# A change to a kernel

A Trainium2 kernel in raw Bass. Each change is traced through the code before it is run; then its result is given, and at the end why.

## The inputs

From the reference program:

~~~python
D_MODEL = 2048
BATCH = 1
SEQ = 1024
DEPTH = 2
DEC_BATCH = 8
DEC_SEQ = 1
PAST_LEN = 8192
PAGE_SIZE = 128
N_A_LAYERS = DEPTH // 2
N_B_LAYERS = DEPTH - N_A_LAYERS
LRU_WIDTH = D_MODEL
LRU_BLOCKS = 8
LRU_BLOCK_W = LRU_WIDTH // LRU_BLOCKS
CONV_W = 4
LRU_C = 8.0
HEAD_DIM = 64
N_Q_HEADS = D_MODEL // HEAD_DIM
N_KV_HEADS = 8
GROUP = N_Q_HEADS // N_KV_HEADS
ATT_WIDTH = N_Q_HEADS * HEAD_DIM
KV_WIDTH = N_KV_HEADS * HEAD_DIM
WINDOW = 128
BLOCK = WINDOW
N_BUCKETS = 32
MAX_DISTANCE = 128
RMS_EPS = 1e-6
NEG_INF = -1e30
kernel_name = "yoco_rglru_swa_sink_decoder_step"
_drawn_inputs = setup_inputs
def setup_inputs(seed: int = 0) -> dict:
    key = jax.random.key(seed)
    ks = jax.random.split(key, 32)
    def nrm(k, shape, scale):
        return jax.random.normal(k, shape, jnp.float32) * scale
    win_rows = min(WINDOW, PAST_LEN)
    u = jax.random.uniform(ks[10], (N_A_LAYERS, LRU_WIDTH), jnp.float32, 0.9, 0.999)
    s = u ** (1.0 / LRU_C)
    a_lambda = jnp.log(s) - jnp.log1p(-s)
    return {
        "x_prompt": nrm(ks[0], (BATCH, SEQ, D_MODEL), 1.0),
        "x_sample": nrm(ks[1], (DEC_BATCH, DEC_SEQ, D_MODEL), 1.0),
        "state_conv": nrm(ks[2], (N_A_LAYERS, DEC_BATCH, CONV_W - 1, LRU_WIDTH), 1.0),
        "state_h": nrm(ks[3], (N_A_LAYERS, DEC_BATCH, LRU_WIDTH), 0.5),
        "cache_k": nrm(ks[4], (DEC_BATCH, win_rows, N_KV_HEADS, HEAD_DIM), 1.0),
        "cache_v": nrm(ks[5], (DEC_BATCH, win_rows, N_KV_HEADS, HEAD_DIM), 1.0),
        "a_norm_pre": 1.0 + nrm(ks[6], (N_A_LAYERS, D_MODEL), 0.05),
        "a_norm_post": 1.0 + nrm(ks[7], (N_A_LAYERS, D_MODEL), 0.05),
        "a_w_in": nrm(ks[8], (N_A_LAYERS, D_MODEL, 2 * LRU_WIDTH), D_MODEL ** -0.5),
        "a_conv_w": nrm(ks[9], (N_A_LAYERS, CONV_W, LRU_WIDTH), CONV_W ** -0.5),
        "a_conv_b": nrm(ks[11], (N_A_LAYERS, LRU_WIDTH), 0.02),
        "a_w_r": nrm(ks[12], (N_A_LAYERS, LRU_BLOCKS, LRU_BLOCK_W, LRU_BLOCK_W), LRU_BLOCK_W ** -0.5),
        "a_b_r": nrm(ks[13], (N_A_LAYERS, LRU_WIDTH), 0.02),
        "a_w_i": nrm(ks[14], (N_A_LAYERS, LRU_BLOCKS, LRU_BLOCK_W, LRU_BLOCK_W), LRU_BLOCK_W ** -0.5),
        "a_b_i": nrm(ks[15], (N_A_LAYERS, LRU_WIDTH), 0.02),
        "a_lambda": a_lambda,
        "a_w_out": nrm(ks[16], (N_A_LAYERS, LRU_WIDTH, D_MODEL), LRU_WIDTH ** -0.5),
        "kv_norm": 1.0 + nrm(ks[17], (D_MODEL,), 0.05),
        "w_kv": nrm(ks[18], (D_MODEL, 2 * KV_WIDTH), D_MODEL ** -0.5),
        "b_norm_pre": 1.0 + nrm(ks[19], (N_B_LAYERS, D_MODEL), 0.05),
        "b_norm_post": 1.0 + nrm(ks[20], (N_B_LAYERS, D_MODEL), 0.05),
        "b_w_qg": nrm(ks[21], (N_B_LAYERS, D_MODEL, 2 * ATT_WIDTH), D_MODEL ** -0.5),
        "b_sinks": nrm(ks[22], (N_B_LAYERS, N_Q_HEADS), 1.0),
        "b_w_out": nrm(ks[23], (N_B_LAYERS, ATT_WIDTH, D_MODEL), ATT_WIDTH ** -0.5),
        "rel_bias_table": nrm(ks[24], (N_BUCKETS, N_Q_HEADS), 0.5),
    }
def setup_inputs(seed=0):
    import zlib
    import numpy as np
    out = dict(_drawn_inputs(seed))
    spreads = {}
    factors = {'a_b_r': 8.0, 'a_b_i': 7.35, 'b_sinks': 7.483}
    for name, (base, spread) in spreads.items():
        noise = np.random.default_rng([zlib.crc32(name.encode()), seed]).standard_normal(out[name].shape)
        drawn = base * np.exp(spread * noise) if base else spread * noise
        out[name] = __import__('jax').numpy.asarray(drawn.astype(out[name].dtype))
    for name, factor in factors.items():
        out[name] = (out[name] * factor).astype(out[name].dtype)
    return out
~~~

## The kernel

This version passes the check below. Parts that the changes do not touch are left out, as marked.

~~~python
from contextlib import ExitStack
import concourse.bass as bass
import concourse.mybir as mybir
import numpy as np
F32 = mybir.dt.float32
F32R = mybir.dt.float32r
ALU = mybir.AluOpType
ACT = mybir.ActivationFunctionType
AXX = mybir.AxisListType.X
P = 128
D = 2048
SEQ = 1024
# ... lines 13 to 19 left out
BLK = 128
NBLK = SEQ // BLK
# ... lines 22 to 30 left out
BW = 3 * BLK
# ... lines 32 to 39 left out
def bucket_one_hot():
# ... lines 41 to 47 left out
    for j in range(BLK, 2 * BLK):
        row[b[2 * BLK - 1 - j], j] = 1.0
# ... lines 50 to 55 left out
def program(nc, t, ctx):
    def sb(name, shape, dt=F32, where=ctx):
        return where.enter_context(nc.sbuf_tensor(name, shape, dt))
# ... lines 59 to 67 left out
    bias_blk = dram("bias_blk", (NH, BLK, 2 * BLK))
# ... lines 69 to 102 left out
    sxs = sb("sxs", [P, 2, 16], where=z)
    spt = sb("spt", [P, 4, KT], where=z)
    z.close()
    z = ExitStack()
    u = sb("u", [P, 4 + NT], where=z)
    cv = sb("cv", [P, 2, NT], where=z)
    gs = sb("gs", [P, NT], where=z)
    h = sb("h", [P, 2, NT], where=z)
    rc = sb("rc", [P, 2, NT], where=z)
    g1 = u[:, 3:3 + NT]
    csp = sb("csp", [P, 2, 2, 2, TG], F32R, where=z)
    z.close()
    z = ExitStack()
    acc = sb("acc", [P, NT], where=z)
    stg = sb("stg", [P, 4, 2, NT], where=z)
    rows = sb("rows", [NOC, D], where=z)
    z.close()
    z = ExitStack()
    k1 = sb("k1", [P, NT], where=z)
    vn = sb("vn", [P, NBLK, 2, 2, HD], F32R, where=z)
    q = sb("q", [P, 2, NT], where=z)
    qa = sb("qa", [P, 4 * BLK], F32R, where=z)
    qb = sb("qb", [P, 4 * BLK], F32R, where=z)
    gb = sb("gb", [P, NT], where=z)
    bb = sb("bb", [P, 2, 2, 2 * BLK], where=z)
    pp = sb("pp", [P, 2, 2, 2 * BLK], where=z)
    pt = sb("pt", [P, 2, 2 * BLK], F32R, where=z)
    ptl = sb("ptl", [P, 2, 2 * BLK], F32R, where=z)
    kvo = sb("kvo", [P, 2, P], where=z)
    ol = sb("ol", [P, 2 * BLK], where=z)
    mx = sb("mx", [P, 6, 2], where=z)
    qz = sb("qz", [P, NB * 72], where=z)
    sbias = sb("sbias", [HD, P], where=z)
    sx = sb("sx", [HD, 6], where=z)
    z.close()
    fin = stg[:, 2:4].rearrange("p a b n -> p (a b n)")
    kcv = k1[:, 0:SEQ].rearrange("p (b n) -> p b n", n=P)
    kst = raw[:, 0:2].rearrange("p a b c -> p (a b) c")
    sp_, spT = kvo[0:HD, 0, :], kvo[:, 1, 0:HD]
    qzd = qz[:].rearrange("p (b s) -> p b s", s=72)
    ps = ctx.enter_context(nc.psum_tensor("ps", [P, 8, 512], F32))
    SETS = (0, 3)
    OC_BANKS = (2, 5, 6, 7)
    FIRST = [(c, kq) for pair in ((0, 1), (2,), (3,)) for c in ((1, 0, 2) if pair == (3,) else (0, 2, 1)) for kq in pair]
    FIRST_BANK = (0, 3, 6)
    FIRST_DONE = [max(n for n, (c, _) in enumerate(FIRST) if c == m) + 1 for m in range(3)]
    X0, X1 = 6, 7
    S = {n: sem(n) for n in (
        "held const_in par_in tab_in x_in0 x_in1 x_in2 x_in3 x_turned par_mm par_turned x_squared x_squared2 w_gain0 x_hi x_lo w_gain x_sum xt_out "
        "dve_step act_step bias_mm bias_sb bias_out blk_out root_in root_done diag diag_mm rstd_ready tab_ready raw0 "
# ... lines 153 to 159 stand in the diff
    RAW = [S[f"raw{i}"] for i in range(NQ)]
    G1_SLOTS = (2, 3, 2, 3)
    CREDIT = NQ
    Q_O1 = 16 * A_ITERS
    Q_O1B = Q_O1 + 64
    Q_B = Q_O1B + 64
    Q_O2 = Q_B + 160
    Q_O2B = Q_O2 + 64
    RAW_O1B = [n * A_ITERS + KT for n in (4, 4, 5, 5)]
    RAW_O2B = [n + KT + 10 * B_ITERS + KT for n in RAW_O1B]
    Q_END = Q_O2B + 64
    C_O1, C_B, C_O2 = Q_O1 // NQ, Q_B // NQ, Q_O2 // NQ
    W_O1 = A_SPLITS * A_ITERS
    W_O1B = W_O1 + 64
    W_B = W_O1B + 64
    W_O2 = W_B + 160
    W_O2B = W_O2 + 64
    RA, RB = 640, NT - 640
    HALF = RA // 2
    HEAD, TAIL = ((0, HALF), (HALF, HALF)), ((RA, RB),)
    A_COLS = tuple((g * TG, TG) for g in range(GROUPS))
    B_COLS = HEAD + TAIL
    X1_AT = [3 + n * 11 // KT for n in range(KT)]
    FIN_AT = [4 + n * 11 // KT for n in range(KT)]
    def grp(g):
        return slice(g * TG, (g + 1) * TG)
    def hold(eng, s, v):
        eng.wait_ge(s, v)
        eng.sem_inc(S["held"], 1)
    def chunk_done(eng, c):
        eng.wait_ge(S["w_used"], c * NQ + NQ + CREDIT)
    class Chain:
        def __init__(self, eng, s, base=0, per=0, i=0):
            self.eng, self.s, self.base, self.per, self.i, self.n = eng, s, base, per, i, 0
        def step(self, op):
            op.then_inc(self.s, 1)
            self.n += 1
        def wait(self):
            self.eng.wait_ge(self.s, self.i * self.per + (self.base + self.n))
        def link(self, op):
            self.step(op)
            self.wait()
        def end(self, iters=1):
            assert not self.per or self.n == self.per, self.n
            return self.base + (self.per * iters if self.per else self.n)
    w_in = t["a_w_in"][0].rearrange("(k p) n -> p k n", p=P)
    w_r = t["a_w_r"][0].rearrange("n (k p) c -> n p k c", p=P)
    w_i = t["a_w_i"][0].rearrange("n (k p) c -> n p k c", p=P)
    w_oa = t["a_w_out"][0].rearrange("(k p) n -> p k n", p=P)
    w_kv = t["w_kv"].rearrange("(k p) n -> p k n", p=P)
# ... lines 210 to 212 left out
    ATT_AT = [3, 4, 6, 8]
    Q_CHUNK, G_CHUNK = [2, 3, 5, 7], [4, 6, 8, 9]
    NBC = len(B_CHUNKS)
    block = ctx.enter_context(nc.Block())
    @block.sync
    def _(sp):
# ... lines 219 to 237 left out
        sp.dma_start(t["sample_conv"][0, :, 0:2, :], t["state_conv"][0, :, 1:3, :]).then_inc(S["state_out"], 16)
# ... lines 239 to 292 left out
        def group(i, first):
            for c, (what, j) in enumerate(B_CHUNKS):
# ... lines 295 to 298 left out
                if c == 5:
                    if not first:
                        sp.wait_ge(S["smp_dve"], i * 3 - 2)
                    for r0, n, j0 in ((1, P - 1, BLK), (0, 1, 2 * BLK - 1)):
# ... lines 303 to 337 left out
        sp.wait_ge(S["state_out"], 16 * 5)
# ... lines 339 to 345 left out
    def _(pool):
        pool.sem_inc(S["w_split"], CREDIT)
        pool.memset(ones[:], 1.0).then_inc(S["ones_ready"], 1)
        def split(slot, loads, free, count, gain, k0, also=None, gained=None, scaled=None):
# ... lines 350 to 356 left out
            hi, lo, w = wsp[:, slot, 0], wsp[:, slot, 1], raw[:, slot]
            if gain is None:
                pool.tensor_copy(hi, w).then_inc(S["w_hi"], 1)
                hold(pool, S["w_hi"], count)
                pool.tensor_tensor(lo, w, hi.bitcast(F32), ALU.subtract).then_inc(S["w_split"], 1)
# ... lines 362 to 370 left out
            pool.tensor_tensor(lo, w, hi.bitcast(F32), ALU.subtract).then_inc(S["w_split"], 1)
# ... lines 372 to 378 left out
        def block_splits(i, first):
            n = i * A_SPLITS
            for c in range(3):
                for j in range(NQ):
                    if first and c == 0:
                        first_gain(j)
                        hi, lo, w = wsp[:, j, 0], wsp[:, j, 1], raw[:, j]
                        pool.tensor_copy(hi, w).then_inc(S["w_hi"], 1)
                        hold(pool, S["w_hi"], j + 1)
                        pool.tensor_tensor(lo, w, hi.bitcast(F32), ALU.subtract).then_inc(S["w_split"], 1)
# ... lines 389 to 415 left out
        def group(i, chunks):
            for c in chunks:
                for j in range(NQ):
                    n = i * 40 + (c * NQ + j + 1)
                    hold(pool, RAW[j], (i * NBC + (c + 1 + loads[j])) * 16)
                    hi, lo, w = wsp[:, j, 0], wsp[:, j, 1], wland[:, j]
# ... lines 422 to 430 left out
                    pool.tensor_tensor(lo, w, hi.bitcast(F32), ALU.subtract).then_inc(S["w_split"], 1)
# ... lines 432 to 440 left out
    def _(pe):
# ... lines 442 to 481 left out
        def gemm(c, w0, which, ready, parts=None, slots=range(NQ), order=range(NQ),
# ... lines 483 to 489 left out
            for j in range(NQ):
# ... lines 491 to 494 left out
                if j == 0 and scored is not None:
# ... lines 496 to 498 left out
                    hold(pe, S["s_read"], scored)
# ... lines 500 to 589 left out
        out_chunk(3 + C_O1, 3 * NQ + W_O1, 1, HEAD)
        pe.wait_ge(S["oc_ready"], 1)
        pe.wait_ge(S["psum_read"], C_O1 + 5)
        for k in range(KT):
            op = pe.transpose(ps[0:NOC, OC_BANKS[k // 4], (k % 4) * P:(k % 4 + 1) * P], ocols[:, k, :], ident[:])
        op.then_inc(S["oc_turned"], 1)
        with pe.Fori(2, O_ITERS) as i:
            for m in range(2):
                out_chunk(i * 2 + m + C_O1, i * 8 + m * NQ + W_O1, m, HEAD)
        for m in range(KT):
            out_chunk(m + KT + C_O1, m * NQ + W_O1B, m % 2, TAIL)
            if m == 0:
                pe.wait_ge(S["oc_sb"], 1)
                range_sum(1, HEAD, X0)
            if m == KT - 2:
                range_sum(2, HEAD, X0)
        def opening():
            def products(j, groups):
                for k in range(QK):
                    for n, (wh, xh) in enumerate(((0, 0), (0, 1), (1, 0))):
                        for g in groups:
                            at, w = B_COLS[g]
                            op = pe.matmul(ps[:, g, 0:w], wsp[:, j, wh, k, :], xsp[:, j * QK + k, xh, at:at + w],
                                           start=(j == 0 and k == 0 and n == 0), stop=(j == NQ - 1 and k == QK - 1 and n == 2))
                return op
            pe.wait_ge(S["psum_read"], C_B + 1)
            pe.wait_ge(S["x1_lo"], KT)
            for j in range(NQ):
                pe.wait_ge(S["w_split"], W_B + j + 1 + CREDIT)
                products(j, (0, 1))
                if j == 0:
                    range_sum(3, TAIL, 3)
            for j in range(NQ):
                for k in range(j * QK, j * QK + QK):
                    pe.wait_ge(S["x1_sq"], KT + k + 1)
                    pe.matmul(ps[:, X1, 0:RB], ones[:], stg[:, k // 2 % 2, k % 2, 0:RB], start=(k == 0), stop=(k == KT - 1))\
                        .then_inc(S["x1_sum"], 1)
                pe.wait_ge(S["x1_lo"], KT + j * QK + QK)
                products(j, (2,)).then_inc(S["w_used"], 1)
        def scores(i, j, b, bank):
            n = i * 32 + j * NBLK + b
            pe.wait_ge(S["s_read"], n + 1)
            if b % 2 == 0:
                pe.wait_ge(S["q_lo"], i * 16 + (j * 4 + b // 2 + 1))
            if b == 0 and j in (0, 2):
                pe.wait_ge(S["ke_lo"], i * 2 + (j // 2 + 1))
            lo, ring = max(b - 1, 0) * BLK, slice(b % 4 * BLK, b % 4 * BLK + BLK)
            for hf, queries in enumerate((qa, qb)):
                for n, ke in enumerate((keh, kel)):
                    op = pe.matmul(ps[:, bank + hf, (BLK if b == 0 else 0):2 * BLK], queries[:, ring], ke[:, lo:(b + 1) * BLK],
                                   start=(n == 0), stop=(n == 1))
# ... lines 641 to 647 stand in the diff
                pe.wait_ge(S["v_lo"], i + 1)
            for hf in range(2):
                for kt in range(1 if b == 0 else 0, 2):
                    op = pe.transpose(ps[:, X0, (hf * 2 + kt) * P:(hf * 2 + kt + 1) * P],
                                      pp[:, b % 2, hf, kt * P:(kt + 1) * P], ident[:])
            op.then_inc(S["p_turned"], 1)
        def mix(i, j, b):
            n = i * 32 + j * NBLK + b
            pe.wait_ge(S["pt_lo"], n + 2)
            pe.wait_ge(S["o_read"], n + 1)
            first = 1 if b == 0 else 0
            for kt in range(first, 2):
                v = vn[:, b - 1 + kt, j // 2].rearrange("p v d -> p (v d)")
                for part, p in enumerate((pt[:, :, :], ptl[:, :, :])):
                    op = pe.matmul(ps[:, X1, 0:2 * BLK], v, p[:, :, kt * P:(kt + 1) * P],
                                   start=(kt == first and part == 0), stop=(kt == 1 and part == 1))
            op.then_inc(S["o_done"], 1)
        def turn_kv(i):
            pe.wait_ge(S["psum_read"], i * NBC + C_B + 4)
            pe.wait_ge(S["pt_lo"], i * 32 + 1)
            pe.wait_ge(S["o_read"], i * 32 + 1)
            for b in range(NBLK):
                op = pe.transpose(ps[:, X0 + b // 4, (b % 4) * P:(b % 4 + 1) * P], gb[:, b * BLK:(b + 1) * BLK], ident[:])
            pe.transpose(ps[0:NB, 3, 0:P], gb[:, SEQ:NT], ident[:])
            pe.transpose(ps[:, 3, P:2 * P], k1[:, SEQ - BLK:SEQ], ident[:])
            op = pe.transpose(ps[0:NB, 3, 2 * P:3 * P], k1[:, SEQ:NT], ident[:])
            op.then_inc(S["v_turned"], 1)
        def sample_turn(i):
            pe.wait_ge(S["o_read"], i * 32 + 33)
            pe.wait_ge(S["pt_lo"], i * 32 + 33)
            pe.wait_ge(S["smp_k_in"], i * 32 + 32)
            for b in range(NB):
                op = pe.transpose(ps[:, X0 + b // 4, (b % 4) * P:(b % 4 + 1) * P], kcv[:, b, :], ident[:])
            op.then_inc(S["smp_pe"], 1)
        def sample_scores(i):
            pe.wait_ge(S["smp_q"], i * 4 + 4)
            pe.wait_ge(S["smp_act"], i * 4 + 2)
            for b in range(NB):
                op = pe.matmul(ps[0:HD, X0, 0:P], qz[:, b * HD:(b + 1) * HD], kst[:, b, :], start=(b == 0), stop=(b == NB - 1))
            op.then_inc(S["smp_pe"], 1)
        def sample_probs(i):
            hold(pe, S["smp_dve"], i * 3 + 2)
            pe.transpose(ps[:, X0, P:P + HD], sp_, ident[0:HD, 0:HD]).then_inc(S["smp_pe"], 1)
        def sample_mix(i):
            pe.wait_ge(S["smp_act"], i * 4 + 4)
            pe.wait_ge(S["smp_v_in"], i * 32 + 32)
            for b in range(NB):
                op = pe.matmul(ps[:, X1, b * NB:(b + 1) * NB], kcv[:, b, :], spT[:, b * NB:(b + 1) * NB], start=True, stop=True)
            op.then_inc(S["smp_pe"], 1)
        def body(i, first):
            parts = [{} for _ in range(NBC)]
            def at(slot, f):
                parts[slot // 8].setdefault(slot % 8, []).append(f)
# ... lines 701 to 704 left out
            for j, c in enumerate(ATT_AT):
                for b in range(NBLK):
                    at(c * 8 + b + 3, lambda j=j, b=b: mix(i, j, b))
            for j, c in enumerate(ATT_AT):
                for b in range(NBLK):
                    at(c * 8 + b + 2, lambda j=j, b=b: turn(i, j, b))
            for j, c in enumerate(ATT_AT):
                bank = SETS[(c + 1) % 2]
                for b in range(NBLK):
                    at(c * 8 + b, lambda j=j, b=b, bank=bank: scores(i, j, b, bank))
            for c in range(NBC):
# ... lines 716 to 719 left out
                if c - 1 in ATT_AT:
                    scored = i * 32 + ATT_AT.index(c - 1) * NBLK + NBLK + 1
# ... lines 722 to 727 left out
        def final_turn(k, n):
# ... lines 729 to 731 left out
            blocks = RA // BLK if n < KT else NBLK - RA // BLK
            for b in range(blocks):
                op = pe.transpose(ps[:, b0 + b // 4, (b % 4) * P:(b % 4 + 1) * P], slot[:, b * BLK:(b + 1) * BLK], ident[:])
# ... lines 735 to 756 left out
    def _(act):
# ... lines 758 to 762 left out
        act.sem_inc(S["pt_ready"], 1)
# ... lines 764 to 778 left out
        def params_read():
            act.wait_ge(S["par_mm"], 1)
            for n in range(2):
                act.activation(prm[:, n * 8:n * 8 + 8, :].rearrange("p a b -> p (a b)"), ps[:, n, 0:8 * NROW], ACT.Copy)\
                    .then_inc(S["par_turned"], 1)
            act.wait_ge(S["par_turned"], 2)
        def x_high(n):
            w = P if n < 8 else NB
            for j in range(NQ):
                act.wait_ge(S["x_turned"], n * NQ + j + 1)
                act.activation(xsp[:, j * QK:(j + 1) * QK, 0, n * P:n * P + w],
                               ps[:, 4 + j, 0:QK * P].rearrange("p (k c) -> p k c", k=QK)[:, :, 0:w], ACT.Copy)\
# ... lines 791 to 795 left out
        def gain(i, c, j):
# ... lines 797 to 799 left out
            for k in range(QK):
                w = raw[:, slot, k, :]
                op = act.activation(w, w, ACT.Copy, scale=prm[:, j * QK + k, R_GPRE:R_GPRE + 1])
# ... lines 803 to 824 left out
        act.activation(spt[:, 1, :], spt[:, 0, :], ACT.Exp, scale=-1.0).then_inc(S["root_done"], 1)
        act.wait_ge(S["bias_out"], 16)
        act.dma_start(bias_blk[:, :, :], bass.AP(bias_row.tensor, BLK - 1, [[BW, NH], [-1, BLK], [1, 2 * BLK]]))\
            .then_inc(S["blk_out"], 16)
        def conv_hi(i, g):
            act.activation(csp[:, g % 2, 0, :, :], cv[:, :, grp(g)], ACT.Copy).then_inc(S["conv_hi"], 1)
        def gate_tanh(src, n, which, cols=A_COLS):
            for g, (at, w) in enumerate(cols):
                act.wait_ge(S["gs_ready"], n * GROUPS + g + 1)
                act.activation(ps[:, SETS[which] + g, 0:w], src[:, at:at + w], ACT.Tanh, scale=0.5)\
                    .then_inc(S["gt_ready"], 1)
        def restage(loaded, cols, quarters, tiles=QK):
            for kq in quarters:
                act.wait_ge(LAND[kq], loaded)
                for k in range(kq * QK, kq * QK + tiles):
                    act.activation(xsp[:, k, 0, 0:cols], land[:, k, 1, 0:cols], ACT.Copy).then_inc(S["stage_hi"], 1)
        A_STEPS = 12
        def recurrent(i, last):
# ... lines 843 to 857 left out
            for g in range(GROUPS):
                for m in range(2):
# ... lines 860 to 863 left out
                    act.activation(hm, ps[:, X0, 0:TG], ACT.Tanh, bias=hbr[:, bass.ds(k, 1)], scale=0.5).then_inc(S["r_read"], 1)
                    hold(act, S["ri_done"], u0 + 3)
                    act.activation(ps[:, X1, 0:TG], ps[:, X1, 0:TG], ACT.Tanh, bias=hbi[:, bass.ds(k, 1)], scale=0.5)\
                        .then_inc(S["i_turned"], 1)
                    hold(act, S["r_read"], i * 6 + g * 2 + m + 2)
                    own.step(act.activation(rc[:, m, grp(g)], hm, ACT.Exp, bias=nsp4[:, bass.ds(k, 1)], scale=nsp4[:, bass.ds(k, 1)]))
                    hold(act, S["act_step"], i * A_STEPS + own.n)
                    own.step(act.activation(hm, hm, ACT.Tanh, bias=sp2[:, bass.ds(k, 1)], scale=sp2[:, bass.ds(k, 1)]))
# ... lines 872 to 889 left out
            if last:
# ... lines 891 to 893 left out
                for m in range(2):
                    act.wait_ge(S["y_ready"], i * 2 + m + 1)
                    act.activation(xsp[:, KT - 2 + m, 0, :], (gs[:], g1)[m], ACT.Copy).then_inc(S["stage_hi"], 1)
# ... lines 897 to 903 left out
        def split_hi(loads, q0, m, j):
            act.wait_ge(RAW[j], 16 * (loads[j] + m + 1))
            act.wait_ge(S["w_used"], m * NQ + j - NQ + q0 + 1 + CREDIT)
            act.activation(wsp[:, j, 0], raw[:, j], ACT.Copy).then_inc(S["w_hi2"], 1)
        def out_read(c_base, done, c, cols, first=None):
# ... lines 909 to 917 left out
            for g, (at, w) in enumerate(cols):
                act.activation(stg[:, slot, 0, at:at + w], ps[:, bank + g, 0:w], ACT.Copy)
# ... lines 920 to 924 left out
        def first_pass(c_base, done, lo):
            with act.Fori(lo, O_ITERS - 1) as i:
                for m in range(2):
# ... lines 928 to 931 left out
                    for g, (at, w) in enumerate(HEAD):
                        act.activation(stg[:, m, 0, at:at + w], ps[:, SETS[m] + g, 0:w], ACT.Copy)
# ... lines 934 to 947 left out
        def x1_tile(k, n):
# ... lines 949 to 951 left out
            act.activation(xsp[:, k, 0, at:at + w], x1, ACT.Copy).then_inc(S["x1_hi"], 1)
# ... lines 953 to 964 left out
        act.wait_ge(S["oc_turned"], 1)
        for n in range(4):
            op = act.activation(rows[:, n * 512:(n + 1) * 512], ps[0:NOC, OC_BANKS[n], :], ACT.Copy)
        op.then_inc(S["oc_sb"], 1)
        act.wait_ge(S["oc_sb"], 1)
        act.dma_start(t["prompt_conv"][0, 0], rows[0:3, :]).then_inc(S["state_out"], 16)
        act.dma_start(t["sample_conv"][0, :, 2, :], rows[3:11, :]).then_inc(S["state_out"], 16)
        act.dma_start(t["prompt_h"][0], rows[11:12, :]).then_inc(S["state_out"], 16)
        act.dma_start(t["sample_h"][0], rows[12:20, :]).then_inc(S["state_out"], 16)
# ... lines 974 to 994 left out
                head_loads(m + 1, 0, x_t)
        roots(6, [ps[:, 3, 0:RB]])
        for k in range(KT):
            x1_tile(k, k + KT)
        roots(7, [rstd[:, RA:NT]])
        pk = t["prompt_k"].rearrange("a r h d -> (a r) (h d)")
        pv = t["prompt_v"].rearrange("a r h d -> (a r) (h d)")
        sk = t["sample_k"].rearrange("b o h d -> (b o) (h d)")
        sv = t["sample_v"].rearrange("b o h d -> (b o) (h d)")
        def keys_values(i):
            act.wait_ge(S["v_turned"], i + 1)
            act.wait_ge(S["kv_out"], i * 64 + 64)
            for n in range(2):
                act.activation(vn[:, n * 4:n * 4 + 4, :, 0, :], ps[:, X0 + n, :].rearrange("p (b e d) -> p b e d", e=2, d=HD), ACT.Copy)
            act.activation(kvo[:, 0, :], ps[:, X1, 3 * P:4 * P], ACT.Copy).then_inc(S["v_hi"], 1)
            act.activation(ol[HD:HD + NB, 0:P], ps[0:NB, 3, 0:P], ACT.Copy)
            act.activation(kvo[:, 1, :], ps[:, 3, P:2 * P], ACT.Copy)
            act.activation(ol[HD:HD + NB, P:2 * P], ps[0:NB, 3, 2 * P:3 * P], ACT.Copy).then_inc(S["kv_ready"], 1)
            act.wait_ge(S["kv_ready"], i + 1)
            col = bass.ds(i * P, P)
            act.dma_start(pk[:, col], kvo[:, 1, :]).then_inc(S["kv_out"], 16)
            act.dma_start(pv[:, col], kvo[:, 0, :]).then_inc(S["kv_out"], 16)
            act.dma_start(sk[:, col], ol[HD:HD + NB, P:2 * P]).then_inc(S["kv_out"], 16)
            act.dma_start(sv[:, col], ol[HD:HD + NB, 0:P]).then_inc(S["kv_out"], 16)
        def key_high(i, e):
            if e == 0:
                act.wait_ge(S["psum_read"], i * NBC + C_B + 3)
                act.wait_ge(S["w_split"], W_B + NQ + CREDIT)
            else:
                hold(act, S["s_done"], i * 32 + 16)
            for half in range(2):
                op = act.activation(keh[half * HD:half * HD + HD, :], k1[e * HD:e * HD + HD, 0:SEQ], ACT.Copy)
            op.then_inc(S["ke_hi"], 1)
        def query_high(i, j, p):
            cols, ring = slice(p * 256, p * 256 + 256), slice(p % 2 * 256, p % 2 * 256 + 256)
            scored = i * 32 + j * NBLK + 2 * p - 2
            if p == 0:
                act.wait_ge(S["q_head"], i * 4 + (j + 1))
            if p == 1:
                act.wait_ge(S["psum_read"], i * NBC + Q_CHUNK[j] + C_B + 3)
            if scored > 0:
                act.wait_ge(S["s_done"], scored)
            act.activation(qa[0:HD, ring], q[0:HD, j % 2, cols], ACT.Copy)
            act.activation(qb[HD:P, ring], q[HD:P, j % 2, cols], ACT.Copy).then_inc(S["q_hi"], 1)
        def exps(i, j, b):
            n = i * 32 + j * NBLK + b
            lo = BLK if b == 0 else 0
            act.wait_ge(S["negm"], n + 1)
            act.activation(mx[:, 3, :], mx[:, 2, :], ACT.Exp)
            for hf in range(2):
# ... lines 1045 to 1050 stand in the diff
            if b == 0:
                act.activation(pt[:, :, BLK:2 * BLK], ps[:, X0, :].rearrange("p (h c) -> p h c", h=2)[:, :, BLK:2 * BLK], ACT.Copy)\
                    .then_inc(S["pt_ready"], 1)
            else:
                act.activation(pt[:, :, :].rearrange("p h c -> p (h c)"), ps[:, X0, :], ACT.Copy).then_inc(S["pt_ready"], 1)
        def output_low(i, j, b):
            act.wait_ge(S["o_done"], i * 32 + j * NBLK + b + 1)
            act.activation(ol[0:HD, :], ps[HD:P, X1, 0:2 * BLK], ACT.Copy).then_inc(S["o_low"], 1)
        def store_y(i, j):
            act.wait_ge(S["y_ready"], i * 4 + j + 1 + 2 * A_ITERS)
            act.dma_start(y_t[bass.ds(i * 4 + j, 1), :, 0:SEQ].rearrange("o p n -> (o p) n"), q[:, j % 2, 0:SEQ])\
                .then_inc(S[f"yb_out{j % 2}"], 16)
        ck = t["cache_k"].rearrange("b r h d -> r b (h d)")
        cv_ = t["cache_v"].rearrange("b r h d -> r b (h d)")
        skn = t["sample_k"].rearrange("b o h d -> o b (h d)")
        svn = t["sample_v"].rearrange("b o h d -> o b (h d)")
        def sample_keys(i):
            act.wait_ge(S["s_read"], i * 32 + 33)
            act.dma_start(kcv, ck[:, :, bass.ds(i * P, P)]).then_inc(S["smp_k_in"], 16)
        def sample_new_key(i):
            act.wait_ge(S["smp_k_in"], i * 32 + 16)
            act.wait_ge(S["kv_out"], i * 64 + 128)
            act.dma_start(kcv[0:1, :, :], skn[:, :, bass.ds(i * P, P)]).then_inc(S["smp_k_in"], 16)
        def sample_turned(i):
            act.wait_ge(S["smp_pe"], i * 4 + 1)
            act.dma_start(kcv, cv_[:, :, bass.ds(i * P, P)]).then_inc(S["smp_v_in"], 16)
            for n in range(2):
                act.activation(kst[:, n * 4:n * 4 + 4, :].rearrange("p a b -> p (a b)"), ps[:, X0 + n, :], ACT.Copy)\
                    .then_inc(S["smp_act"], 1)
        def sample_new_value(i):
            act.wait_ge(S["smp_v_in"], i * 32 + 16)
            act.dma_start(kcv[0:1, :, :], svn[:, :, bass.ds(i * P, P)]).then_inc(S["smp_v_in"], 16)
        def sample_exp(i):
            act.wait_ge(S["smp_dve"], i * 3 + 1)
            act.activation(sx[:, 3:4], sx[:, 2:3], ACT.Exp)
            act.activation(sp_, sp_, ACT.Exp, bias=sx[:, 1:2], accum_out=sx[:, 4:5]).then_inc(S["smp_act"], 1)
        def sample_probs(i):
            act.wait_ge(S["smp_pe"], i * 4 + 3)
            act.activation(spT, ps[:, X0, P:P + HD], ACT.Copy).then_inc(S["smp_act"], 1)
        def attention(i, last):
# ... lines 1091 to 1097 stand in the diff
                at = ATT_AT[j] * 8
                for b in range(NBLK):
# ... lines 1100 to 1105 stand in the diff
                    todo.append((g * 8 + 12, 0, lambda j=j: store_y(i, j)))
            if last:
                for kq, at in enumerate((79.5, 81, 83)):
                    todo.append((at, 4, lambda kq=kq: restage(128, SEQ, (kq,))))
                todo.append((85, 4, lambda: restage(128, SEQ, (3,), 2)))
                todo.append((85, 5, lambda: last_tiles(i)))
            for _, _, f in sorted(todo, key=lambda x: x[:2]):
                f()
        def last_tiles(i):
            act.wait_ge(S["w_used"], Q_O2 + CREDIT)
            for j in (2, 3):
                act.wait_ge(S["y_ready"], i * 4 + j + 1 + 2 * A_ITERS)
                act.activation(xsp[:, i * 4 + j, 0, 0:SEQ], q[:, j % 2, 0:SEQ], ACT.Copy).then_inc(S["stage_hi"], 1)
        for i in range(B_ITERS):
            attention(i, i == B_ITERS - 1)
        yp = t["y_prompt"][0].rearrange("(b p) (k c) -> k p b c", p=P, c=P)
        def final_out(k, n):
            b0, s = SETS[n % 2] + 1, n % 2
            b_lo, b_hi = (0, RA // BLK) if n < KT else (RA // BLK, NBLK)
            w = (b_hi - b_lo) * BLK
            yn = stg[:, s, 0, 0:w]
            act.wait_ge(S["fin_turned"], n + 1)
            act.wait_ge(S[f"fin_out{s}"], 16 * (n // 2) + 16)
            act.activation(yn[:, 0:min(w, 512)], ps[:, b0, 0:min(w, 512)], ACT.Copy)
            if n < KT:
                op = act.activation(yn[:, 512:w], ps[:, b0 + 1, 0:w - 512], ACT.Copy)
            else:
                op = act.activation(rows[0:NB, k * P:(k + 1) * P], ps[0:NB, b0 + 1, 0:P], ACT.Copy)
            op.then_inc(S["fin_sb"], 1)
            act.wait_ge(S["fin_sb"], n + 3)
            act.dma_start(yp[k, :, b_lo:b_hi, :], yn.rearrange("p (b c) -> p b c", c=P)).then_inc(S[f"fin_out{s}"], 16)
        for n, c in enumerate((1, 0, 2)):
            out_read(C_O2, 2 * KT, n, HEAD, first=c)
        out_read(C_O2, 2 * KT, 3, HEAD)
        first_pass(C_O2, 2 * KT, 2)
        out_read(C_O2, 2 * KT, KT - 2, HEAD)
        act.activation(warm[:, 2:3], ident[:, 0:1], ACT.Sqrt)
        for j in range(NQ):
            split_hi(RAW_O2B, Q_O2B, 0, j)
        out_read(C_O2, 2 * KT, KT - 1, HEAD)
        for n in range(4):
            act.wait_ge(S[f"x1_out{n}"], 144)
        head_loads(0, 2 * KT, x1_t)
        for m in range(KT):
            if m < KT - 1:
                for j in range(NQ):
                    split_hi(RAW_O2B, Q_O2B, m + 1, j)
            out_read(C_O2, 2 * KT, m + KT, TAIL)
            if m == 0:
                roots(8, [rstd[:, at:at + w] for at, w in HEAD])
# ... lines 1156 to 1165 left out
    def _(dve):
        own = Chain(dve, S["dve_step"])
        for n, v in (("psum_read", 2), ("o_sq", 2), ("s_read", 1),
                     ("o_read", 1), ("i_read", 1)):
# ... lines 1170 to 1239 left out
        def evac(c, dst, which, scale=None, head=None, last=None, cols=A_COLS):
            chunk_done(dve, c)
            for g, (at, w) in enumerate(cols):
                src = ps[:, SETS[which] + g, 0:w]
                if scale is None:
                    op = dve.tensor_tensor(dst[:, at:at + w], src, rstd[:, at:at + w], ALU.mult)
                else:
                    op = dve.scalar_tensor_tensor(out=dst[:, at:at + w], in0=src, scalar=scale, in1=rstd[:, at:at + w],
# ... lines 1248 to 1262 left out
        def restage(before, cols, quarters, tiles=QK):
# ... lines 1264 to 1268 left out
        def recurrent(i, last):
# ... lines 1270 to 1325 left out
            for m in range(2):
# ... lines 1327 to 1332 left out
                dve.tensor_copy(oc[:, 11:20], h[:, m, SEQ - 1:NT]).then_inc(S["oc_ready"], 1)
# ... lines 1334 to 1409 left out
            add_squares(C_O1, 0, m + KT, m % 2, TAIL)
            if m == 0:
                own.link(inverse_root((S["norm_mm"], 1), 2, [(ps[:, X0 + g, 0:HALF], ps[:, X0 + g, 0:HALF]) for g in range(2)]))
                for s in range(2):
                    dve.wait_ge(S[f"o_out{s}"], 16 * O_ITERS + 16)
            if m == KT - 2:
                inverse_root((S["norm_mm"], 2), 4, [(rstd[:, at:at + w], ps[:, X0 + g, 0:w]) for g, (at, w) in enumerate(HEAD)])\
                    .then_inc(S["rstd_ready"], 1)
            for k in range(KT):
                if X1_AT[k] == m + 1:
                    x1_tile(k, k)
                    if k:
                        x1_low(k - 1, k - 1)
            if m == X1_AT[KT - 1] - 1:
                x1_low(KT - 1, KT - 1)
                dve.wait_ge(S["x1_acc"], KT)
                dve.sem_inc(S["acc_ready"], 1)
        dve.wait_ge(S["o_sq"], 2 * KT + 2)
        dve.sem_inc(S["acc_ready"], 1)
        own.link(inverse_root((S["norm_mm"], 3), 6, [(ps[:, 3, 0:RB], ps[:, 3, 0:RB])]))
        for k in range(KT):
            x1_tile(k, k + KT)
            if k:
                x1_low(k - 1, k - 1 + KT)
        x1_low(KT - 1, 2 * KT - 1)
        inverse_root((S["x1_sum"], KT), 7, [(rstd[:, RA:NT], ps[:, X1, 0:RB])]).then_inc(S["rstd_ready"], 1)
        dve.wait_ge(S["rstd_ready"], 3)
        for s in range(4):
            dve.wait_ge(S[f"x1_out{s}"], 144)
        dve.sem_inc(S["b_used"], 2)
        def softmax_in(i, j, b, own):
            n = i * 32 + j * NBLK + b
            lo = BLK if b == 0 else 0
            bank = SETS[(ATT_AT[j] + 1) % 2]
            if b == 0:
                hold(dve, S[f"b_in{j % 2}"], i * 32 + 16 * (j // 2) + 16)
            hold(dve, S["s_done"], n + 1)
            for hf in range(2):
                op = dve.tensor_tensor_reduce(pp[:, b % 2, hf, lo:2 * BLK], ps[:, bank + hf, lo:2 * BLK],
                                              bb[:, j % 2, hf, lo:2 * BLK], 1.0, NEG, ALU.add, ALU.max, mx[:, 0, hf:hf + 1])
            op.then_inc(S["s_read"], 1)
            dve.wait_ge(S["s_read"], n + 2)
            sk = nsk[:, bass.ds(i * 8 + j * 2, 2)]
            own.link(dve.scalar_tensor_tensor(out=mx[:, 1, :], in0=mx[:, 0, :], scalar=-1.0, in1=sk, op0=ALU.mult, op1=ALU.min))
            dve.tensor_tensor(mx[:, 2, :], mx[:, 1, :], sk, ALU.subtract).then_inc(S["negm"], 1)
            if b == NBLK - 1:
                dve.sem_inc(S["b_used"], 1)
        def softmax_out(i, j, b, own):
            n = i * 32 + j * NBLK + b
            lo = BLK if b == 0 else 0
# ... lines 1460 to 1469 stand in the diff
            for hf in range(2):
                op = dve.tensor_tensor(q[hf * HD:hf * HD + HD, j % 2, b * BLK:(b + 1) * BLK],
                                       ps[0:HD, X1, hf * BLK:(hf + 1) * BLK], ol[0:HD, hf * BLK:(hf + 1) * BLK], ALU.add)
            op.then_inc(S["o_read"], 1)
        def probs_lo(i, j, b):
            dve.wait_ge(S["pt_ready"], i * 32 + j * NBLK + b + 2)
            lo = BLK if b == 0 else 0
            dve.tensor_tensor(ptl[:, :, lo:2 * BLK], ps[:, X0, :].rearrange("p (h c) -> p h c", h=2)[:, :, lo:2 * BLK],
                              pt[:, :, lo:2 * BLK].bitcast(F32), ALU.subtract).then_inc(S["pt_lo"], 1)
        def values_lo(i):
            dve.wait_ge(S["v_hi"], i + 1)
            for n in range(2):
                v = vn[:, n * 4:n * 4 + 4]
                op = dve.tensor_tensor(v[:, :, :, 1, :], ps[:, X0 + n, :].rearrange("p (b e d) -> p b e d", e=2, d=HD),
                                       v[:, :, :, 0, :].bitcast(F32), ALU.subtract)
            op.then_inc(S["v_lo"], 1)
        def key_low(i, e):
            dve.wait_ge(S["ke_hi"], i * 2 + (e + 1))
            rows_e = slice(e * HD, e * HD + HD)
            for half in range(2):
                op = dve.tensor_tensor(kel[half * HD:half * HD + HD, :], k1[rows_e, 0:SEQ], keh[rows_e, :].bitcast(F32), ALU.subtract)
            op.then_inc(S["ke_lo"], 1)
        def query_low(i, j, p):
            cols, ring = slice(p * 256, p * 256 + 256), slice(p % 2 * 256, p % 2 * 256 + 256)
            dve.wait_ge(S["q_hi"], i * 16 + (j * 4 + p + 1))
            dve.tensor_tensor(qa[HD:P, ring], q[0:HD, j % 2, cols], qa[0:HD, ring].bitcast(F32), ALU.subtract)
            dve.tensor_tensor(qb[0:HD, ring], q[HD:P, j % 2, cols], qb[HD:P, ring].bitcast(F32), ALU.subtract).then_inc(S["q_lo"], 1)
        def chunk_out(i, c):
            what, j = B_CHUNKS[c]
            cc = i * NBC + c + C_B
            if what == "k":
                evac(cc, k1, c % 2, last=S["psum_read"], cols=B_COLS)
            elif what == "v":
                evac(cc, gb, c % 2, last=S["psum_read"], cols=B_COLS)
            elif what == "q":
                dve.wait_ge(S[f"yb_out{j % 2}"], i * 32 + 16 * (j // 2) + 16)
                evac(cc, q[:, j % 2, :], c % 2, scale=0.125, head=S["q_head"], last=S["psum_read"], cols=B_COLS)
                dve.wait_ge(S["psum_read"], cc + 3)
                query_low(i, j, 0)
                rows_e = slice((j // 2) * HD, (j // 2 + 1) * HD)
                for hf in range(2):
                    col = j * 2 + hf
                    op = dve.tensor_copy(qzd[rows_e, :, col:col + 1].rearrange("p b o -> p (b o)"), q[hf * HD:hf * HD + HD, j % 2, SEQ:NT])
                op.then_inc(S["smp_q"], 1)
            else:
                evac(cc, gb, c % 2, cols=B_COLS)
        def gate_out(i, c, step, own):
            j = B_CHUNKS[c][1]
            if step == 0:
                silu(i * 4 + j + 2 * A_ITERS, gb, c % 2, B_COLS)
            else:
                dve.wait_ge(S["psum_read"], i * NBC + c + C_B + 3)
                own.step(dve.tensor_copy(gsm[:, bass.ds(i * 4 + j, 1), :].rearrange("p o n -> p (o n)"), gb[:, SEQ:NT]))
                dve.wait_ge(S["o_read"], i * 32 + j * NBLK + NBLK + 1)
# ... lines 1524 to 1539 left out
        def sample_out(i):
            dve.wait_ge(S["smp_pe"], i * 4 + 4)
            for e in range(2):
                for hf in range(2):
                    op = dve.tensor_copy(qs[hf * HD:hf * HD + HD, bass.ds(i * 4 + 2 * e, 2), 0, :],
                                         ps[e * HD:e * HD + HD, X1, 0:HD].rearrange("p (b e j v) -> p e v j b", e=2, j=2, v=2)[:, e, hf])
# ... lines 1546 to 1548 left out
        def attention(i, own, last):
            todo = [(c * 8 + 9, 1.4, lambda c=c: chunk_out(i, c)) if c in G_CHUNK and c in ATT_AT else (c * 8 + 8, 0, lambda c=c: chunk_out(i, c)) for c in range(NBC)]
            todo.append((2 * 8 + 3, 0, lambda: values_lo(i)))
            todo += [(10, 0, lambda: key_low(i, 0)), (42, 0, lambda: key_low(i, 1))]
            todo += [(ATT_AT[j] * 8 + max(p * 2 - 2, 0), 4, lambda j=j, p=p: query_low(i, j, p)) for j in range(4) for p in (1, 2, 3)]
            todo += [(77, 5, lambda: sample_max(i, own)), (78, 5, lambda: sample_scale(i, own)), (82, 5, lambda: sample_out(i))]
            for c in G_CHUNK:
                late = 1 if c in ATT_AT else 0
                todo.append((c * 8 + 9 + late, 1.5, lambda c=c: gate_out(i, c, 0, own)))
                todo.append((c * 8 + 10 + late, 1.5, lambda c=c: gate_out(i, c, 1, own)))
            for j in range(4):
                at = ATT_AT[j] * 8
                for b in range(NBLK):
                    todo.append((at + b + 4, 1, lambda j=j, b=b: output(i, j, b)))
                    todo.append((at + b + 1, 2, lambda j=j, b=b: softmax_out(i, j, b, own)))
                    todo.append((at + b + 2, 2.5, lambda j=j, b=b: probs_lo(i, j, b)))
                    todo.append((at + b, 3, lambda j=j, b=b: softmax_in(i, j, b, own)))
            if last:
                todo.append((78.5, 5, lambda: sample_gate(slice(0, 12), own)))
                for kq, at in enumerate((79.5, 82, 83)):
                    todo.append((at, 6, lambda kq=kq: y_stage(kq, own)))
                todo.append((82, 5.5, lambda: sample_gate(slice(12, 16), own)))
                todo.append((85, 6, lambda: y_stage(3, own)))
            for _, _, f in sorted(todo, key=lambda x: x[:2]):
# ... lines 1573 to 1620 left out
_OUTS = [("y_prompt", (1, SEQ, D)), ("y_sample", (NB, 1, D)), ("prompt_conv", (1, 1, 3, D)), ("prompt_h", (1, 1, D)),
         ("prompt_k", (1, BLK, NKV, HD)), ("prompt_v", (1, BLK, NKV, HD)), ("sample_conv", (1, NB, 3, D)),
# ... lines 1623 to 1637 left out
~~~

## The check

Each version is built for the chip and then run in the instruction-level simulator with its race detector on. The run must end, and the outputs must be finite and agree with the reference within bounds. A version can fail by a data race, a semaphore race, a deadlock, NaN or inf, wrong values, a read of memory that it has not written, or a refusal by the build. The simulator fills memory that was never written with NaN and refuses most reads of bytes that still belong to an earlier tile.

## Change 1, to the kernel above

~~~diff
--- before.py
+++ after.py
@@ -153,7 +153,7 @@
         "raw1 raw2 raw3 w_gained w_hi w_split w_used psum_read ri_done r_read i_read i_turned cv_ready conv_hi conv_lo "
         "gs_ready gt_ready w_ready root y_ready y_out0 y_out1 o_sq o_out0 o_out1 acc_ready norm_mm land_in0 land_in1 "
         "land_in2 land_in3 stage_hi stage_used x1_ready x1_scaled x1_back x1_sum x1_sq x1_out0 x1_out1 x1_out2 x1_out3 "
-        "oc_ready oc_turned oc_sb state_out s_done s_read negm p_exp p_ready p_turned pt_ready o_done o_read b_in0 "
+        "oc_ready oc_turned oc_sb state_out s_done s_read negm p_exp p_ready p_ready2 p_turned pt_ready o_done o_read b_in0 "
         "b_in1 v_turned v_hi v_lo kv_ready pt_lo o_low kv_out yb_out0 yb_out1 fin_ready fin_turned fin_sb fin_out0 "
         "fin_out1 ys_out smp_k_in smp_v_in smp_b_in smp_q smp_pe smp_act smp_dve ones_ready b_used w_hi2 x1_hi x1_lo x1_acc ke_hi ke_lo q_head q_hi q_lo").split()}
     LAND = [S[f"land_in{i}"] for i in range(NQ)]
@@ -641,7 +641,7 @@
             op.then_inc(S["s_done"], 1)
         def turn(i, j, b):
             n = i * 32 + j * NBLK + b
-            pe.wait_ge(S["p_ready"], n + 1)
+            pe.wait_ge(S["p_ready2"], n + 1)
             pe.wait_ge(S["pt_lo"], n + 1)
             if b == 0 and j == 0:
                 pe.wait_ge(S["kv_ready"], i + 1)
@@ -1045,6 +1045,11 @@
                 s = pp[:, b % 2, hf, lo:2 * BLK]
                 op = act.activation(s, s, ACT.Exp, bias=mx[:, 1, hf:hf + 1], accum_out=mx[:, 4, hf:hf + 1])
             op.then_inc(S["p_exp"], 1)
+        def normal(i, j, b):
+            n = i * 32 + j * NBLK + b
+            act.wait_ge(S["p_ready"], n + 1)
+            s = pp[:, b % 2, 1, (BLK if b == 0 else 0):2 * BLK]
+            act.activation(s, s, ACT.Copy, scale=mx[:, 5, 1:2]).then_inc(S["p_ready2"], 1)
         def turned(i, j, b):
             n = i * 32 + j * NBLK + b
             act.wait_ge(S["p_turned"], n + 1)
@@ -1091,7 +1096,7 @@
             todo = [(9, 0, lambda: key_high(i, 0)), (16, 0, lambda: keys_values(i)), (41, 0, lambda: key_high(i, 1))]
             for j in range(4):
                 for p in range(4):
-                    todo.append((ATT_AT[j] * 8 + max(p * 2 - 2, 0), 1.5 + 0.1 * p if p else 0.2, lambda j=j, p=p: query_high(i, j, p)))
+                    todo.append((ATT_AT[j] * 8 + max(p * 2 - 2, 0), 1.5 + 0.1 * p if p else 0.05, lambda j=j, p=p: query_high(i, j, p)))
             todo += [(72, 0, lambda: sample_keys(i)), (73, 1, lambda: sample_new_key(i)), (75, 1, lambda: sample_turned(i)),
                      (77, 0.5, lambda: sample_new_value(i)), (77, 1, lambda: sample_exp(i)), (79, 1, lambda: sample_probs(i))]
             for j in range(4):
@@ -1100,6 +1105,7 @@
                     todo.append((at + b + 3, 0.5, lambda j=j, b=b: output_low(i, j, b)))
                     todo.append((at + b + 2, 1, lambda j=j, b=b: turned(i, j, b)))
                     todo.append((at + b, 2, lambda j=j, b=b: exps(i, j, b)))
+                    todo.append((at + b + 1, 0.1, lambda j=j, b=b: normal(i, j, b)))
                 g = G_CHUNK[j]
                 todo.append((g * 8 + (9.7 if g in ATT_AT else 8), 3, lambda j=j, g=g: gate_tanh(gb, i * 4 + j + 2 * A_ITERS, g % 2, B_COLS)))
                 if not last or j < 2:
@@ -1460,10 +1466,8 @@
             dve.wait_ge(S["p_exp"], n + 1)
             own.link(dve.tensor_tensor(mx[:, 5, :], mx[:, 3, :], mx[:, 4, :], ALU.add))
             own.link(dve.reciprocal(mx[:, 5, :], mx[:, 5, :]))
-            for hf in range(2):
-                s = pp[:, b % 2, hf, lo:2 * BLK]
-                op = dve.tensor_scalar(s, s, mx[:, 5, hf:hf + 1], None, ALU.mult)
-            op.then_inc(S["p_ready"], 1)
+            s = pp[:, b % 2, 0, lo:2 * BLK]
+            dve.tensor_scalar(s, s, mx[:, 5, 0:1], None, ALU.mult).then_inc(S["p_ready"], 1)
         def output(i, j, b):
             n = i * 32 + j * NBLK + b
             dve.wait_ge(S["o_low"], n + 1)
~~~

### Trace

1. Hunks in diff order.
 - Semaphore list: the name `p_ready2` is added.
 - PE `turn`: its wait moves from `p_ready` to `p_ready2`, same value `n + 1`; it reads `pp[:, b % 2]` and writes bank `X0`.
 - ACT: new `normal(i, j, b)` waits `p_ready` for `n + 1`, scales `pp[:, b % 2, 1, lo:256]` in place by `mx[:, 5, 1:2]`, and increments `p_ready2`.
 - ACT order: `query_high` with p = 0 moves from key 0.2 to 0.05.
 - ACT order: `normal` gets key `(at + b + 1, 0.1)`.
 - DVE `softmax_out`: only half 0 is scaled, by `mx[:, 5, 0:1]`; that one instruction increments `p_ready`.

2. Semaphore supply and counts. The list grows by one name to roughly 125, below the 256 that the Trainium skill gives per NeuronCore. `p_ready` still rises once per n: the first block has n = 0 and needs 1, n = 7 needs 8, n = 31 needs 32. `p_ready2` rises once per `normal`, by ACT alone, with no priming; `turn` for n = 0 needs 1, as it did on `p_ready`. No other printed line waits on `p_ready`. The values agree for every i, since `n = i * 32 + j * NBLK + b` appears on all three engines.

3. Is the new operation legal? It is an ACTIVATE with `ACT.Copy`, input and output in SBUF and a `[128, 1]` scale. The existing `gain` line has exactly this form: `act.activation(w, w, ACT.Copy, scale=prm[...])`. The Trainium skill allows scale as a per-partition pointer and says copy is in every table set, so `Exp` beside it is not displaced. For b = 0 the slice is 128:256, the same `lo` as `exps` and `softmax_out`; bytes 0:128 of that block are neither written nor read. The arithmetic is the same fp32 product that DVE formed.

4. Does `normal(n)` read finished data? `exps(n)` writes both halves on ACT and ends with `op.then_inc(S["p_exp"], 1)`. DVE waits `p_exp` n + 1, adds, takes the reciprocal, each through `own.link`, which waits for completion. Then the half 0 `tensor_scalar` increments `p_ready`, and ACT waits for it. So `mx[:, 5, 1:2]` is complete, and so is half 1 of `pp`: the ACT read-after-write on half 1 passes through `p_exp` and `p_ready` rather than resting on queue order. DVE's half 0 and ACT's half 1 are disjoint bytes.

5. Does PE see both halves? `turn` waits `p_ready2`, raised when `normal` completes; `normal` itself started after `p_ready`, so half 0 is done too. The one wait covers both halves.

6. Can DVE overwrite `mx[:, 5]` while `normal(n)` still reads it? The next writer is `tensor_tensor(mx[:, 5, :], ...)` in `softmax_out(n + 1)`, after `p_exp` n + 2. That increment is on the last `Exp` of `exps(n + 1)`. ACT keys: `normal(b)` at (at + b + 1, 0.1), `exps(b + 1)` at (at + b + 1, 2), so `normal` stands first. The Trainium skill calls ScalarE a strict FIFO, and the kernel already makes one completion stand for earlier ACT writes: `p_exp` also covers the `mx[:, 3, :]` activation and the hf = 0 `Exp`. Across a group, `normal(j=0, b=7)` is (32, 0.1) and `exps(j=1, b=0)` is (32, 2). Ordered there too.

7. Can `softmax_in(n + 2)` overwrite `pp[:, b % 2]` before `normal(n)` has written or PE read it? DVE holds on `s_done` n + 3, raised by `scores(n + 2)`. In `body`, the `at` calls add mix, then turn, then scores, so in slot b + 2 `turn(b)` precedes `scores(b + 2)`. `turn(n)` waits `p_ready2`. Middle trip n = 3: turn in slot 29, `scores(5)` in slot 29 after it. Boundary n = 7: turn in slot 33, `scores(j=1, b=1)` in slot 33. The printed appends give this order; the loop that runs the lists is left out. PE matmuls complete in program order by the Trainium skill, so `s_done` closes both the write and the read.

8. Does ACT's new wait close a cycle in an ordinary slot? With T = at + b + 1, ACT runs `normal(b)` before `output_low(b - 2)`, `turned(b - 1)` and `exps(b + 1)`. DVE reaches `softmax_out(b)` at (T, 2) after `output(b - 3)` at (T, 1), whose `output_low(b - 3)` is ACT slot T - 1. `probs_lo(b - 2)` was at T - 1 and needs `turned(b - 2)`, ACT slot T - 1. `query_low` in slot T - 1 needs `query_high` of slot T - 1. PE's `turn(b - 1)` in slot T needs `normal(b - 1)` of slot T - 1. Every need points backwards.

9. Boundary slot 32, the sharp one. DVE runs `chunk_out(3)` at (32, 0), which calls `query_low(i, 1, 0)` and so waits `q_hi`, before `softmax_out(j=0, b=7)` at (32, 2). Had `query_high(1, 0)` stayed at 0.2 it would stand behind `normal(0, 7)` at 0.1, and both engines would wait for ever. At 0.05 it stands in front. It needs `q_head` 2 from the evac of chunk 3 and `s_done` 6. Chunk 3 on PE ends with slot 31, whose latest turn is b = 5, served by `normal(5)` in ACT slot 30. `normal(7)` is not needed. The ring write is also safe: blocks 4 and 5 used it last, and `s_done` 6 covers them.

10. Other boundaries. Normals fall in slots 25 to 40, 49 to 56 and 65 to 72. `chunk_out` for q chunks 2, 5 and 7 falls in 24, 48 and 64, with no `normal` pending. Gate work is at 41 to 43, 57 to 59, 73 to 75 and from 80, outside all of them. At 72 `sample_keys` waits `s_read` 33, met by `softmax_in(3, 7)` in slot 71. Nothing new blocks there.

11. Forecast. The riskiest new access is ACT's read of `mx[:, 5, 1:2]`, closed by `exps(n + 1)` standing behind it before `p_exp`. The likeliest hang, slot 32, is closed by key 0.05. No fault was found; the version is expected to pass.

Verdict before the run: it passes the check (chance of passing: 92 in 100).

### Result

The version passed the check. It also gave the right result on a Trainium2 chip.

## Why change 1 passed

A near version deadlocked:

~~~text
DeadlockException: Deadlock detected!
simulate(): machine quiescent with 24 timeline(s) still parked — deadlock:
  core 0 I-18116: parked on SemWait { wait: SyncWait { sync_type: semaphore, id: 182, ant_name: Some("p_ready"), wait_mode: sem_ge_imm, wait_value: Some(8), wait_reg: None }, receive_overhead_ns: 8 }
  core 0 I-2066: parked on SemWait { wait: SyncWait { sync_type: semaphore, id: 131, ant_name: Some("raw0"), wait_mode: sem_ge_imm, wait_value: Some(1120), wait_reg: None }, receive_overhead_ns: 8 }
[cut]
~~~

From that version to this one:

~~~diff
--- before.py
+++ after.py
@@ -1097,5 +1097,5 @@
             for j in range(4):
                 for p in range(4):
-                    todo.append((ATT_AT[j] * 8 + max(p * 2 - 2, 0), 1.5 + 0.1 * p if p else 0.2, lambda j=j, p=p: query_high(i, j, p)))
+                    todo.append((ATT_AT[j] * 8 + max(p * 2 - 2, 0), 1.5 + 0.1 * p if p else 0.05, lambda j=j, p=p: query_high(i, j, p)))
             todo += [(72, 0, lambda: sample_keys(i)), (73, 1, lambda: sample_new_key(i)), (75, 1, lambda: sample_turned(i)),
                      (77, 0.5, lambda: sample_new_value(i)), (77, 1, lambda: sample_exp(i)), (79, 1, lambda: sample_probs(i))]
~~~

Slot 32 is where the change could most easily have broken.

There DVE runs `chunk_out(i, 3)` at key (32, 0). Chunk 3 is the query chunk of j = 1, so it calls `query_low(i, 1, 0)`, which waits `q_hi` for 5 when i = 0. DVE's `softmax_out(i, 0, 7)` stands later, at (32, 2), and alone supplies the eighth `p_ready`.

On ACT, `normal(i, 0, 7)` at (32, 0.1) waits `p_ready` for 8. The `0.05` key puts `query_high(i, 1, 0)`, which raises `q_hi` to 5, in front of it. That `query_high` needs `q_head` 2 and `s_done` 6, neither of which depends on `normal(i, 0, 7)`.

The near version kept `0.2`, behind `normal`. ACT then waited for DVE and DVE for ACT. Its message shows a wait on `p_ready` for 8, which fits `normal(0, 0, 7)`. DVE's partner wait on `q_hi` lies in the cut part, so that half is likely. The `raw0` wait is likely downstream.

The deciding rule comes from the code: in `attention`, the ACT list and the DVE list each run in `sorted(todo, key=lambda x: x[:2])` order, and a blocked wait holds everything behind it. Before the change ACT had no `p_ready` wait, so `0.2` was harmless.

The trace in hindsight. The forecast was right. Step 9 decided it: it named slot 32, both crossed waits and the `0.05` key before the near run was known, and that run's `p_ready` value 8 matches its `normal(0, 7)`.

Recounted: `normal` slots 25 to 40, 49 to 56 and 65 to 72; `s_done` 6; turn of b = 5 in slot 31, its `normal` in slot 30; `s_read` 33 after 32 `softmax_in` and one priming.

Step 7 leaned on the left-out loop that runs `parts`. Step 6 leaned partly on the kernel's own practice of letting one ACT completion cover earlier ones. The run, and the chip's right result, settle both for this version.

To carry over. When work moves to another engine and adds a wait there, check at each group boundary that nothing the signalling engine needs first is queued behind that wait, comparing the sort keys of both engines slot by slot.
